# A change to a kernel

A Trainium2 kernel in raw Bass. Each change is traced through the code before it is run; then its result is given, and at the end why.

## The inputs

From the reference program:

~~~python
D_MODEL = 1024
BATCH = 1
SEQ = 256
DEPTH = 1
SSM_EXPAND = 1
D_INNER = SSM_EXPAND * D_MODEL
SSM_HEAD_DIM = 64
SSM_HEADS = D_INNER // SSM_HEAD_DIM
SSM_GROUPS = 4
D_STATE = 128
CONV_K = 4
CONV_DIM = D_INNER + 2 * SSM_GROUPS * D_STATE
SSD_CHUNK = 128
DT_MIN = 1e-3
DT_MAX = 1e-1
NSA_HEAD_DIM = 64
NSA_HEADS = D_MODEL // NSA_HEAD_DIM
NSA_GROUPS = 4
NSA_REP = NSA_HEADS // NSA_GROUPS
NSA_WIDTH = NSA_HEADS * NSA_HEAD_DIM
NSA_KV_WIDTH = NSA_GROUPS * NSA_HEAD_DIM
CMP_BLOCK = 32
CMP_STRIDE = 16
CMP_HIDDEN = 2 * NSA_HEAD_DIM
SEL_BLOCK = 64
SEL_TOPN = 8
WINDOW = 256
Q_BLOCK = 64
N_EXPERTS = 32
TOP_K = 4
D_EXPERT = D_MODEL
SWIGLU_ALPHA = 1.702
SWIGLU_LIMIT = 7.0
NORM_EPS = 1e-5
IN_WIDTHS = (
    D_INNER,
    CONV_DIM,
    SSM_HEADS,
    NSA_WIDTH,
    NSA_KV_WIDTH, NSA_KV_WIDTH,
    NSA_KV_WIDTH, NSA_KV_WIDTH,
    NSA_KV_WIDTH, NSA_KV_WIDTH,
    3 * NSA_HEADS,
    2 * D_MODEL,
)
IN_DIM = int(sum(IN_WIDTHS))
~~~

The reference program's inputs, by name, type and shape:

~~~text
x: float32 [1, 256, 1024]
mix_norm_w: float32 [1, 1024]
w_in: float32 [1, 1024, 7744]
conv_w: float32 [1, 4, 2048]
conv_b: float32 [1, 2048]
dt_bias: float32 [1, 16]
a_log: float32 [1, 16]
d_skip: float32 [1, 16]
ssm_norm_w: float32 [1, 1024]
cmp_pos_k: float32 [1, 32, 64]
cmp_w1_k: float32 [1, 2048, 128]
cmp_w2_k: float32 [1, 128, 64]
cmp_pos_v: float32 [1, 32, 64]
cmp_w1_v: float32 [1, 2048, 128]
cmp_w2_v: float32 [1, 128, 64]
w_branch_ssm: float32 [1, 1024, 1024]
w_branch_nsa: float32 [1, 1024, 1024]
w_out: float32 [1, 1024, 1024]
ffn_norm_w: float32 [1, 1024]
router_w: float32 [1, 1024, 32]
router_b: float32 [1, 32]
w_gate_up: float32 [1, 32, 1024, 2048]
b_gate_up: float32 [1, 32, 2048]
w_down: float32 [1, 32, 1024, 1024]
b_down: float32 [1, 32, 1024]
final_norm_w: float32 [1024]
~~~

## The kernel

This version passes the check below. Parts that the changes do not touch are left out, as marked.

~~~python
from contextlib import ExitStack
import concourse.bass as bass
from concourse import mybir
F32 = mybir.dt.float32
# ... lines 5 to 10 stand in the diff
P = 128
D = 1024
SEQ = 256
T = SEQ // P
KT = D // P
# ... lines 16 to 21 left out
EXPERTS = 32
TOPK = 4
EPS = 1e-5
NEG = -1e30
CAP = 64
RING = 12
STREAM = 4
# ... lines 29 to 39 left out
UNITS = ([("xbc", m) for m in range(8)] + [("small", 0), ("kc", 0), ("vc", 0), ("ks", 0), ("kw", 0),
# ... lines 41 to 43 left out
NU = len(UNITS)
SPLIT_UNITS = [u for u, (kind, _) in enumerate(UNITS) if kind not in ("w1k", "w1v")]
POOL_UNITS = [u for n, u in enumerate(SPLIT_UNITS) if UNITS[u][0] in ("mg", "bs")]
def token_order():
    u = {x: n for n, x in enumerate(UNITS)}
    out = []
    def unit(kind, m=0):
        out.extend([("H", u[(kind, m)]), ("P", u[(kind, m)])])
# ... lines 52 to 90 left out
    for k in range(17):
# ... lines 92 to 102 left out
        if k < 16:
            out.append(("PT", k))
    out += halves + [("LD", 0)]
    for m in range(4):
        unit("bn", m)
        if m >= 1:
# ... lines 109 to 115 stand in the diff
        order.append(token)
        if token[0] == "H" and token[1] in SPLIT_UNITS[1:]:
            i = SPLIT_UNITS.index(token[1]) - 1 + SPLITS
            if i < len(SPLIT_UNITS):
                due.append(("W", SPLIT_UNITS[i]))
# ... lines 121 to 125 left out
def hybrid_block(nc, x, mix_norm_w, w_in, conv_w, conv_b, dt_bias, a_log, d_skip, ssm_norm_w,
# ... lines 127 to 129 left out
    with ExitStack() as ctx:
        def sb(name, shape, dt=F32):
            return ctx.enter_context(nc.sbuf_tensor(name, shape, dt))
        def sem(name):
            return ctx.enter_context(nc.semaphore(name))
        def part(t, off, *dims):
            n = 1
            for d in dims:
                n *= d
            names = "abcde"[:len(dims)]
            rank = len(t.shape) - 1
            flat = t[:] if rank == 1 else t[:].rearrange(
                "p " + " ".join("wxyz"[:rank]) + " -> p (" + " ".join("wxyz"[:rank]) + ")")
            v = flat[:, off:off + n]
            if len(dims) == 1:
                return v
            return v.rearrange("p (" + " ".join(names) + ") -> p " + " ".join(names),
                               **{c: d for c, d in zip(names[1:], dims[1:])})
        def at_place(name, shape, place, dt=F32R):
            return nc.alloc_sbuf_tensor_at(name, shape, dt, offset=place)
        ring_at = -(-nc.sbuf_base // 32) * 32
        ring = sb("ring", [P, RING, SLOT])
        X = sb("X", [P, T, D])
        ht_at = -(-nc.sbuf_base // 32) * 32
        HT = sb("HT", [P, KT, SEQ])
        XC = sb("XC", [P, 16, SEQ])
# ... lines 156 to 160 left out
        XDT = sb("XDT", [P, 3 * D])
        ST = sb("ST", [P, D])
        E = sb("E", [P, 2, 512])
        ec_at = -(-nc.sbuf_base // 32) * 32
        EC = sb("EC", [P, 2, 512])
        CTE = sb("CTE", [P, 2, 512])
# ... lines 167 to 174 stand in the diff
        IDN = sb("IDN", [P, P])
# ... lines 176 to 181 stand in the diff
        IOT = sb("IOT", [P, P])
        EIO = sb("EIO", [P, EXPERTS])
        TH3 = sb("TH3", [P, 3])
# ... lines 185 to 190 left out
        RB = sb("RB", [P, EXPERTS])
# ... lines 192 to 197 left out
        ss = sb("ss", [P, 8])
        HID = sb("HID", [P, 2, GROUPS, 16])
        BDK = sb("BDK", [P, GROUPS, 2, 16])
        AMX = sb("AMX", [P, 3, 4, 4])
# ... lines 202 to 224 left out
        RW_ = part(GM, 0, KT, EXPERTS)
# ... lines 226 to 232 left out
        SP = [part(XDT, 0, 2, 2, 256), part(XDT, 1024, 2, 2, 256), part(TH, 0, 2, 2, 256)]
        PTS = part(XDT, 2048, 2, 512)
        MG = GA[:, :, 0:D]
        H2 = part(XC, 0, T, D)
# ... lines 237 to 243 stand in the diff
        LBU = part(HT, 0, 512)
        ABU = part(HT, 512, 512)
        ATS = part(HT, 1024, 4, P)
        YSB = part(HT, 1536, 512)
# ... lines 248 to 259 stand in the diff
        MX8 = part(QT, 1872, T, 8)
        OH4 = part(XDT, 0, T, TOPK, EXPERTS)
# ... lines 262 to 267 stand in the diff
        psum = ctx.enter_context(nc.psum_tensor("psum", [P, 8, 512], F32))
        ring_full = [sem(f"ring_full{i}") for i in range(STREAM)]
        slot_full = [sem(f"slot_full{i}") for i in range(SLOTS)]
        unit_done = sem("unit_done")
        x_in = [sem(f"x_in{t}") for t in range(T)]
        wl_pool = sem("wl_pool")
        proj_free = [sem(f"proj_free{i}") for i in range(3)]
        (rows_in, small_in, late_in, const_done, dve_own, act_own, pool_own, hn_ready, ht_full,
# ... lines 276 to 281 left out
         pt_act, pt_dve, pv_full, pv_read, mg_ready, mt_full, mt_ready, x2_ready, ss_ready, sq_root,
         h2_ready, h2t_full, h2t_act, h2t_dve, rt_full, lg_ready, mx_ready, te_ready, msk_ready,
# ... lines 284 to 290 stand in the diff
            "ecs_done m_done cte_done y_full y_read st_full st_ready csr_full csr_ready kcp_ready "
            "hid_act hid_full hid_t3 hid_th hid_ready hvr_ready k2_full k2_ready v2_full v2_ready "
            "gy_ready sq_ready gn_full rb_ready yn_ready cs_full cs_sub cs_exp cp_ready cp_full cp_read "
            "sc_full nm_ready ex_done w_ready p_ready pt_full pt_act pt_dve pv_full pv_read mg_ready "
            "mt_full mt_ready x2_ready ss_ready sq_root h2_ready h2t_full h2t_act h2t_dve rt_full "
# ... lines 296 to 302 stand in the diff
            slot_total[u % STREAM] += 16 * loads[u]
            full_at[u] = slot_total[u % STREAM]
        bank_of, freed, uses = {}, {}, [0] * 3
        n = 0
        for u, (kind, _) in enumerate(UNITS):
# ... lines 308 to 314 left out
        def bank(b, *dims, off=0):
            n = 1
            for d in dims:
                n *= d
            v = psum[:, b, off:off + n]
            if len(dims) == 1:
                return v
            names = "abcde"[:len(dims)]
            return v.rearrange("p (" + " ".join(names) + ") -> p " + " ".join(names),
                               **{c: d for c, d in zip(names[1:], dims[1:])})
        NORM_BANKS = (3, 5, 6, 7)
        at_unit = {x: n for n, x in enumerate(UNITS)}
        def taken(eng, kind, m=0):
# ... lines 328 to 336 left out
            def mark(self, ins):
                self.n += 1
                ins.then_inc(self.s, 1)
            def settle(self):
                self.eng.wait_ge(self.s, self.n)
        EX2 = EXPERTS // 2
# ... lines 343 to 348 left out
        def rounds(eng):
            eng.wait_ge(round_ready, 1)
            return eng.value_load(RCI[0:1, 0:1], min_val=EX2 - 1, max_val=4 * EX2 - 1)
        block = ctx.enter_context(nc.Block())
        @block.sync
# ... lines 354 to 366 stand in the diff
                    for hh in range(2):
                        sp.dma_start(DCOL[64 * hh:64 * hh + 64, :], dcol[hh].partition_broadcast(64),
                                     allow_slow_non_contiguous=True).then_inc(small_in, 16)
                    sp.dma_start(W2K[:, 0], cmp_w2_k[0]).then_inc(small_in, 16)
                    sp.dma_start(W2K[:, 1], cmp_w2_k[0]).then_inc(small_in, 16)
                    sp.dma_start(W2V[:], cmp_w2_v[0]).then_inc(small_in, 16)
                    sp.dma_start(RB[:], router_b[0].partition_broadcast(P)).then_inc(small_in, 16)
                if u >= STREAM:
                    if u - STREAM in SPLIT_UNITS:
                        low_ready(sp, SPLIT_UNITS.index(u - STREAM))
                    else:
                        sp.wait_ge(unit_done, u - STREAM + 1)
# ... lines 379 to 446 left out
        def _(pool):
# ... lines 448 to 490 left out
            for kind, k in TOKENS:
# ... lines 492 to 527 left out
                elif kind == "RW":
                    b, nk = k % 3, P * (k // 8 + 1)
                    pool.wait_ge(w_ready, k + 1)
# ... lines 531 to 537 stand in the diff
            own.mark(g.memset(CWP, 0.0))
            own.settle()
            pool.sem_inc(zero_ready, 1)
        @block.tensor
        def _(pe):
            mm = nc.tensor.matmul
            def tr(o, i):
                return nc.tensor.transpose(o, i, IDN[:, :])
            pe.wait_ge(const_done, 1)
            pe.wait_ge(rows_in, 16 * 6)
            tr(bank(4, P), PR[:]).then_inc(par_full, 1)
# ... lines 549 to 556 left out
            def half_unit(u, half):
# ... lines 558 to 577 left out
                for n, (w, src) in enumerate(passes):
                    if w is wl and half == 0:
                        low_ready(pe, i)
                    for k in range(KT):
                        if half == 0 and u == 0 and k % 2 == 0 and n != 1:
                            pe.wait_ge(ht_act if n == 0 else ht_low, k // 2 + 1)
                        if half == 0 and n < 2 and k % 2 == 0 and u == at_unit[("wo", 0)]:
                            pe.wait_ge((mt_ready, mt_low)[n], k // 2 + 1)
                        if feature_major:
                            ins = mm(bank(b, 2, SEQ)[:, half], w[:, k, rows], src[:, k, :],
                                     start=(n == 0 and k == 0), stop=(n == 2 and k == KT - 1))
                        else:
                            ins = mm(bank(b, 2, nco)[:, half], src[:, k, rows], w[:, k, :],
# ... lines 591 to 596 stand in the diff
                elif kind == "P":
                    half_unit(k, 1)
                elif kind == "S1":
# ... lines 600 to 603 left out
                    mm(bank(4, 16, off=32), ONE[:], ADT[:, 0], start=True, stop=True).then_inc(s1_full, 1)
# ... lines 605 to 780 left out
                elif kind == "MT":
                    pe.wait_ge(mg_ready, k + 1)
                    if k >= 2:
                        pe.wait_ge(mt_low, k - 1)
                    for kk in range(2):
                        for t in range(T):
# ... lines 787 to 816 stand in the diff
                    for t in range(T):
# ... lines 818 to 828 stand in the diff
                for k in (2 * j, 2 * j + 1):
                    for c in range(4):
                        at = 2048 * (k % 2) + 512 * c
                        ins = mm(psum[64 * (c % 2):64 * (c % 2) + 64, c // 2, :], XTS[:, k, s],
                                 w[:, at:at + 512], start=False, stop=(k == KT - 1))
                ins.then_inc(unit_done, 1)
# ... lines 835 to 845 left out
            def act_turned(n):
                pe.wait_ge(act_ready, n)
                for jb in range(4):
                    first = 256 * (jb // 2) + jb % 2
# ... lines 850 to 856 left out
            def combine(n, s):
                pe.wait_ge(y_ready, n + 1)
                pe.wait_ge(o_read, n * 2 + 1)
                for t in range(T):
                    for h in range(2):
# ... lines 862 to 879 stand in the diff
                pe.wait_ge(ct_ready, i + 1)
                act_turned(i * 2 + 1)
                gate_up(1, 3, LOOP_SLOT[3], loop_loads(i, 3))
                if not final:
                    pe.wait_ge(o_read, i * 4 + 3)
# ... lines 885 to 888 left out
            with pe.Fori(0, last) as i:
                odd_half(i, False)
# ... lines 891 to 897 stand in the diff
                gate_up(0, 2, LOOP_SLOT[8], loop_loads(i, 8))
# ... lines 899 to 911 left out
        def _(act):
# ... lines 913 to 917 left out
            for w, nrow in rows:
# ... lines 919 to 927 stand in the diff
                act.wait_ge(ring_full[u % STREAM], full_at[u])
                if i >= SPLITS:
                    act.wait_ge(unit_done, SPLIT_UNITS[i - SPLITS] + 1)
                n = KT * (64 if UNITS[u][0] == "small" else 256)
                a(WH[i % SPLITS][:, 0:n], slot_view(u, n), ACT.Copy).then_inc(wh_ready, 1)
            act.wait_ge(par_ready, 1)
            for b in range(4):
                act.wait_ge(ht_full, b + 1)
# ... lines 936 to 939 left out
            act.wait_ge(wh_ready, 1)
            split(1)
            n_th = 0
            for kind, k in TOKENS:
                if kind == "W":
                    split(k)
                elif kind == "LD":
                    act.wait_ge(pv_read, 16)
                    act.wait_ge(unit_done, at_unit[("bs", 3)] + 1)
# ... lines 949 to 964 stand in the diff
                            a(junk[:, 0:1], ss[:, 6:7], ACT.Sqrt)
                    if what in ("w1k", "w1v", "small", "vs", "bs", "bn", "wo"):
                        continue
                    b = bank_of[k]
                    pv = bank(b, 2, SEQ)
                    act.wait_ge(unit_done, k + 1)
                    if what == "xbc":
                        for f in range(2):
                            ch = 2 * m + f
                            ins = a(XC[:, ch], pv[:, f], ACT.Identity, scale=PH[:, 16 + 48 + ch:16 + 49 + ch],
                                    bias=PH[:, ch:ch + 1])
# ... lines 976 to 1066 left out
                elif kind == "SC":
                    b, nk = k % 3, P * (k // 8 + 1)
                    act.wait_ge(nm_ready, k + 1)
                    for hh in range(2):
                        for y in range(2):
                            q = 2 * hh + y
                            ins = a(SP[b][:, hh, y, 0:nk], SP[b][:, hh, y, 0:nk], ACT.Exp,
                                    bias=AMX[:, b, 1, q:q + 1], accum_out=AMX[:, b, 2, q:q + 1])
                    ins.then_inc(ex_done, 1)
                elif kind == "PT":
# ... lines 1077 to 1080 left out
                    a(PTS[:, 0, 0:n], psum[:, 5, 0:n], ACT.Copy).then_inc(pt_act, 1)
                elif kind == "PV":
                    t, j = k // 8, k % 8
                    act.wait_ge(pv_full, k + 1)
                    a(OTH[:, j, P * t:P * t + P], bank(7, P), ACT.Copy).then_inc(ot_high, 1)
# ... lines 1086 to 1089 left out
            act.wait_ge(unit_done, NU)
            for h in range(2):
                act.dma_start(YSB[64 * h:64 * h + EXPERTS], b_down[0][:, 512 * h:512 * h + 512]
                              ).then_inc(bd_in, 16)
# ... lines 1094 to 1118 stand in the diff
            def act_in(n):
                act.wait_ge(at_full, n)
                a(ATS.rearrange("p a b -> p (a b)"), psum[:, 7], ACT.Copy).then_inc(at_ready, 1)
            def down_out(units):
                act.wait_ge(unit_done, units)
                a(YSB, psum[:, 2], ACT.Copy).then_inc(y_ready, 1)
# ... lines 1125 to 1140 stand in the diff
                down_out(units_to(i, 12))
            weights_in(last + 1)
# ... lines 1143 to 1148 left out
            for t in range(T):
                act.wait_ge(final_in, t + 1)
                a(SQX[:, t], X[:, t], ACT.Square, accum_out=ss[:, t:t + 1]).then_inc(ss_ready, 1)
            act.wait_ge(lg_ready, 3)
            a(ss[:, 2:4], ss[:, 0:2], ACT.Sqrt).then_inc(sq_root, 1)
        @block.vector
# ... lines 1155 to 1160 stand in the diff
            dve.wait_ge(ss_ready, 2)
            own.mark(v.tensor_scalar(ss[:, 0:2], ss[:, 0:2], 1.0 / D, EPS, ALU.mult, ALU.add))
            dve.wait_ge(sq_root, 1)
            own.mark(v.reciprocal(ss[:, 4:6], ss[:, 2:4]))
# ... lines 1165 to 1171 stand in the diff
            own.mark(v.tensor_scalar(PH[:, 0:80], PC[:, 16:96], 0.5, None, ALU.mult))
            own.mark(v.tensor_scalar(PH[:, 80:88], PC[:, 8:16], 0.5, None, ALU.mult))
            own.settle()
            dve.sem_inc(par_ready, 1)
            def split(u):
                i = SPLIT_UNITS.index(u)
                dve.wait_ge(wh_ready, i + 1)
                n = KT * (64 if UNITS[u][0] == "small" else 256)
                v.tensor_tensor(WL[i % SPLITS][:, 0:n], slot_view(u, n), WHF[i % SPLITS][:, 0:n], ALU.subtract
                                ).then_inc(wl_ready, 1)
# ... lines 1182 to 1184 left out
            dve.sem_inc(wh_ready, 1)
            v.tensor_tensor(WL[0][:], slot_view(0, SLOT), WHF[0], ALU.subtract).then_inc(wl_ready, 1)
# ... lines 1187 to 1196 left out
            for kind, k in TOKENS:
# ... lines 1198 to 1214 left out
                elif kind == "P":
# ... lines 1216 to 1241 left out
                    elif what == "z":
# ... lines 1243 to 1247 left out
                        dve.sem_inc(proj_free[b], 1)
                        dve.sem_inc(th_used, 1)
                        n_th += 1
                    elif what == "bs":
                        v.scalar_tensor_tensor(out=GA[:, :, 256 * m:256 * m + 256],
                                               in0=GA[:, :, 256 * m:256 * m + 256], scalar=1.0, in1=pv,
                                               op0=ALU.add, op1=ALU.mult).then_inc(proj_free[b], 1)
                    elif what == "bn":
                        ga = GA[:, :, D + 256 * m:D + 256 * m + 256]
                        v.scalar_tensor_tensor(out=ga, in0=ga, scalar=1.0, in1=pv,
                                               op0=ALU.add, op1=ALU.mult).then_inc(proj_free[b], 1)
                        dve.wait_ge(proj_free[b], freed[k] + 1)
# ... lines 1260 to 1265 stand in the diff
                        dve.sem_inc(proj_free[b], 1)
                elif kind == "F":
                    dve.wait_ge(th_ready, n_th + 1)
                    dve.wait_ge(proj_free[bank_of[k]], freed[k] + 1)
# ... lines 1270 to 1462 left out
                elif kind == "PT":
                    n = 2 * P * (k // 8 + 1)
                    dve.wait_ge(pt_full, k + 1)
# ... lines 1466 to 1471 stand in the diff
            v.tensor_scalar(ss[:, 0:2], ss[:, 0:2], 1.0 / D, EPS, ALU.mult, ALU.add).then_inc(lg_ready, 1)
# ... lines 1473 to 1509 stand in the diff
            own.settle()
            for t in range(T):
                own.mark(v.tensor_scalar(RT[:, 5, t, 0:TOPK], RT[:, 2, t, 0:TOPK], RT[:, 4, t, 0:1], None, ALU.mult))
# ... lines 1513 to 1517 left out
            dve.wait_ge(zero_ready, 1)
            for t in range(T):
                for h in range(2):
                    own.mark(v.tensor_reduce(CWP[:, t, h, 0:EXPERTS], OW4[:, t].rearrange("p q e -> p e q"),
# ... lines 1522 to 1559 stand in the diff
                for t in range(T):
                    for s in range(2):
                        v.tensor_scalar(CPR[:, t, s], IOT[:], C2[:, 0, t, s:s + 1], C2[:, 1, t, s:s + 1],
                                        ALU.is_equal, ALU.mult).then_inc(dve_own, 1)
                dve.wait_ge(dve_own, base + 12)
                dve.sem_inc(prep_done, 1)
            def gated(n, units, own_at):
                dve.wait_ge(unit_done, units)
# ... lines 1568 to 1578 left out
            def summed(n):
                for t in range(T):
                    dve.wait_ge(o_full, n * 2 + (t + 1))
                    xo = X[:, t].rearrange("p (a b) -> p a b", a=2)
# ... lines 1583 to 1599 left out
            for t in range(T):
                dve.wait_ge(o_full, last * 4 + (t + 5))
                xo = X[:, t].rearrange("p (a b) -> p a b", a=2)
# ... lines 1603 to 1616 left out
def kernel(**inputs):
# ... lines 1618 to 1623 left out
    for name in _INS:
        a = _np.ascontiguousarray(inputs[name])
        arrays[f"in_{name}_dram"] = a
        args.append(nc.dram_tensor(f"in_{name}_dram", a.shape, _mybir.dt.from_np(a.dtype), kind="ExternalInput").ap())
    args.append(nc.dram_tensor("out_0_dram", (1, 256, 1024), _mybir.dt.float32, kind="ExternalOutput").ap())
# ... lines 1629 to 1631 left out
~~~

## The check

Each version is built for the chip and then run in the instruction-level simulator with its race detector on. The run must end, and the outputs must be finite and agree with the reference within bounds. A version can fail by a data race, a semaphore race, a deadlock, NaN or inf, wrong values, a read of memory that it has not written, or a refusal by the build. The simulator fills memory that was never written with NaN and refuses most reads of bytes that still belong to an earlier tile.

## Change 1, to the kernel above

~~~diff
--- before.py
+++ after.py
@@ -5,6 +5,7 @@
 I32 = mybir.dt.int32
 U32 = mybir.dt.uint32
 F32R = mybir.dt.float32r
+BF16 = mybir.dt.bfloat16
 ALU = mybir.AluOpType
 ACT = mybir.ActivationFunctionType
 AX = mybir.AxisListType
@@ -109,7 +110,12 @@
             out.append(("MT", m - 1))
     out.append(("MT", 3))
     for m in range(4):
-        unit("wo", m)
+        out.append(("H", u[("wo", m)]))
+        if m:
+            out.append(("XX", m - 1))
+        out.append(("P", u[("wo", m)]))
+        if m:
+            out.append(("RM", m - 1))
     order, due = [("W", SPLIT_UNITS[SPLITS - 1])], []
     first, last = out.index(("GR", 0)), out.index(("PT", 15))
     for n, token in enumerate(out):
@@ -167,8 +173,11 @@
         TH = sb("TH", [P, 2, 512])
         VT = sb("VT", [P, 2, T, 256])
         GM = sb("GM", [P, 2, P])
+        qt_at = -(-nc.sbuf_base // 32) * 32
         QT = sb("QT", [P, 8, SEQ])
+        kd_at = -(-nc.sbuf_base // 32) * 32
         KD = sb("KD", [P, 2, GROUPS, SEQ])
+        pr_at = -(-nc.sbuf_base // 32) * 32
         PR = sb("PR", [P, P])
         PC = sb("PC", [P, P])
         PH = sb("PH", [P, 96])
@@ -176,6 +185,7 @@
         UPP = sb("UPP", [P, P])
         UST = sb("UST", [P, P])
         ONE = sb("ONE", [P, P])
+        ONE16 = sb("ONE16", [P, P], BF16)
         CM = sb("CM", [P, 256])
         CMC = sb("CMC", [P, T, 16])
         IOI = sb("IOI", [P, P], I32)
@@ -237,7 +247,11 @@
         H2T = part(XC, 2048, KT, SEQ)
         WFF = part(YV, 0, D)
         WFN = part(YV, 1024, D)
-        BGU = part(KD, 0, 2048)
+        BGF = part(QT, 0, 2048)
+        BG3 = at_place("BG3", [P, 2048], kd_at, BF16)[:]
+        UST16 = at_place("UST16", [P, P], pr_at + 4 * 64, BF16)[:]
+        IDB = part(PR, 0, EXPERTS)
+        WFC = part(PR, 32, KT)
         XTS = part(ZS, 0, KT, 2, CAP)
         SGA = part(ZS, 1024, 512)
         GBU = part(ZS, 1536, 512)
@@ -248,12 +262,12 @@
         CTS = part(QT, 0, 2, T, P)
         SPR = part(QT, 512, T, 2, CAP)
         CPR = part(QT, 768, T, 2, P)
-        OHE = part(QT, 1280, 2, CAP)
+        OHE = at_place("OHE", [P, 2, CAP], qt_at + 4 * 1280, BF16)[:]
         C2 = part(QT, 1408, 2, T, 2)
         SLT = part(QT, 1424, T, EXPERTS)
         CWP = part(QT, 1488, T, 2, CAP)
         CW = CWP[:, :, 0, 0:EXPERTS]
-        MSK = part(QT, 1744, T, EXPERTS)
+        MSK = at_place("MSK", [P, T, EXPERTS], qt_at + 4 * 1744, BF16)[:]
         MFAR = part(XDT, 768, T, EXPERTS)
         junk = part(XDT, 832, 4)
         LG = part(QT, 1808, T, EXPERTS)
@@ -262,6 +276,7 @@
         OW4 = part(XDT, 256, T, TOPK, EXPERTS)
         RT = part(XDT, 512, 16, T, 8)
         SQX = part(XC, 2048, T, D)
+        SQJ = part(XDT, 0, T, 256)
         RJ = part(ring, 0, T, D)
         IX8 = sb("IX8", [P, T, 8], U32)
         RCI = sb("RCI", [P, 1], I32)
@@ -284,7 +299,7 @@
          rk_full, round_ready, cwt_full, final_in, norm_ready, stored, prep_done, xte_full,
          xte_ready, gu_read, ct_full, ct_ready, y_ready, o_full, o_read, g_ready, sig_ready, act_ready,
          at_full, at_ready, zero_ready, cw_ready, gn_read, sq2_ready, bd_in, spr_ready, wh_ready,
-         wl_ready, ys_high, ys_ready, ht_low, mt_low, ot_high) = [sem(n) for n in (
+         wl_ready, ys_high, ys_ready, ht_low, mt_low, ot_high, bg_in, bias_ready, rw_ready, wo_half) = [sem(n) for n in (
             "rows_in small_in late_in const_done dve_own act_own pool_own hn_ready ht_full ht_act "
             "par_full par_ready hv_done th_ready th_used xd_done dt_e dt_w dt_l adt_ready s1_full "
             "cs_ready de_ready xt_full xdt_ready bt_ready xde_ready a_full csb_read gm_ready e_exp "
@@ -296,7 +311,8 @@
             "lg_ready mx_ready te_ready msk_ready rk_full round_ready cwt_full final_in "
             "norm_ready stored prep_done xte_full xte_ready gu_read ct_full ct_ready y_ready o_full "
             "o_read g_ready sig_ready act_ready at_full at_ready zero_ready cw_ready gn_read sq2_ready "
-            "bd_in spr_ready wh_ready wl_ready ys_high ys_ready ht_low mt_low ot_high").split()]
+            "bd_in spr_ready wh_ready wl_ready ys_high ys_ready ht_low mt_low ot_high bg_in bias_ready "
+            "rw_ready wo_half").split()]
         loads = {u: 2 if UNITS[u][0] == "small" else 1 for u in range(NU)}
         full_at, slot_total = {}, [0] * STREAM
         for u in range(NU):
@@ -354,13 +370,12 @@
         def _(sp):
             for t in range(T):
                 sp.dma_start(X[:, t], x[0, P * t:P * t + P]).then_inc(x_in[t], 16)
-            sp.wait_ge(rows_in, 16 * 6)
             def w_cols(w, c0, n):
                 return w[0, :, c0:c0 + n].rearrange("(k p) n -> p k n", p=P)
             first = {"z": OFF_Z, "xbc": OFF_XBC, "q": OFF_Q, "kc": OFF_KC, "vc": OFF_VC, "ks": OFF_KS,
                      "vs": OFF_VS, "kw": OFF_KW, "vw": OFF_VW, "mg": OFF_MG}
             for u, (kind, m) in enumerate(UNITS):
-                if u == 2:
+                if u == STREAM:
                     sp.dma_start(DTB[:], dt_bias[0].partition_broadcast(P)).then_inc(small_in, 16)
                     sp.dma_start(ALG[:], a_log[0].partition_broadcast(P)).then_inc(small_in, 16)
                     dcol = d_skip[0].rearrange("(j two) -> two j", two=2)
@@ -531,7 +546,35 @@
                     v = SP[b][:, :, :, 0:nk]
                     g.tensor_tensor(v, v, AMX[:, b, 3].rearrange("p (h y) -> p h y", h=2).unsqueeze(3)
                                     .to_broadcast([P, 2, 2, nk]), ALU.mult).then_inc(p_ready, 1)
+            pool.wait_ge(late_in, 16 * 4)
+            g.tensor_tensor(RW_, RW_, WFC.unsqueeze(2).to_broadcast([P, KT, EXPERTS]), ALU.mult).then_inc(rw_ready, 1)
+            pool.wait_ge(par_full, 1)
+            pool.wait_ge(ht_full, 1)
+            own.mark(g.tensor_copy(ONE16[:], ONE[:]))
+            own.mark(g.tensor_copy(UST16, UST[:]))
+            own.mark(g.tensor_tensor(IDB[0:96], IDN[0:96, 0:32], IDN[0:96, 32:64], ALU.add))
+            own.settle()
+            own.mark(g.tensor_tensor(IDB[0:96], IDB[0:96], IDN[0:96, 64:96], ALU.add))
+            pool.wait_ge(bg_in, 16 * 3)
+            own.mark(g.tensor_copy(BG3[0:96], BGF[0:96]))
+            own.settle()
+            own.mark(g.tensor_tensor(BGF[0:96], BGF[0:96], BG3[0:96], ALU.subtract))
+            own.settle()
+            own.mark(g.tensor_copy(BG3[32:64], BGF[32:64]))
+            own.mark(g.tensor_copy(BG3[64:96], BGF[64:96]))
+            own.settle()
+            own.mark(g.tensor_tensor(BG3[64:96], BGF[64:96], BG3[64:96], ALU.subtract))
+            own.settle()
+            own.mark(g.tensor_copy(OHE[0:96], IDB[0:96, 0:2].unsqueeze(2).to_broadcast([96, 2, CAP])))
+            own.settle()
+            pool.sem_inc(bias_ready, 1)
+            for m in range(4):
+                cols = slice(256 * m, 256 * m + 256)
+                pool.wait_ge(x2_ready, m + 1 if m < 3 else 5)
+                g.tensor_tensor(H2[:, :, cols], X[:, :, cols], WFF[:, cols].unsqueeze(1).to_broadcast([P, T, 256]),
+                                ALU.mult).then_inc(h2_ready, 1)
             pool.wait_ge(unit_done, NU)
+            pool.wait_ge(h2_ready, 4)
             for r in (32, 96):
                 own.mark(g.memset(YSB[r:r + 32], 0.0))
                 own.settle()
@@ -591,6 +634,13 @@
                                      start=(n == 0 and k == 0), stop=(n == 2 and k == KT - 1))
                 if half == 1:
                     ins.then_inc(unit_done, 1)
+                elif u == at_unit[("wo", 3)]:
+                    ins.then_inc(wo_half, 1)
+            def router(m, t):
+                for kk in range(2):
+                    ins = mm(bank(5 + t, EXPERTS), H2T[:, 2 * m + kk, P * t:P * t + P], RW_[:, 2 * m + kk],
+                             start=(m == 0 and kk == 0), stop=(m == 3 and kk == 1))
+                return ins
             for kind, k in TOKENS:
                 if kind == "H":
                     half_unit(k, 0)
@@ -787,30 +837,42 @@
                             ins = tr(bank(3 + k % 2, 2, T, P)[:, kk, t],
                                      MG[:, t, P * (2 * k + kk):P * (2 * k + kk) + P])
                     ins.then_inc(mt_full, 1)
-            for b in range(4):
-                pe.wait_ge(h2_ready, 2 if b < 2 else 4)
+                elif kind == "XX":
+                    pe.wait_ge(x2_ready, k + 1)
+                    if k == 2:
+                        pe.wait_ge(h2t_act, 1)
+                    for kk in range(2):
+                        for t in range(T):
+                            ins = tr(bank(3 + k % 2, 2, T, P)[:, kk, t],
+                                     X[:, t, P * (2 * k + kk):P * (2 * k + kk) + P])
+                    ins.then_inc(h2t_full, 1)
+                elif kind == "RM":
+                    if k == 0:
+                        pe.wait_ge(rw_ready, 1)
+                    pe.wait_ge(h2t_act, k + 1)
+                    for t in range(T):
+                        router(k, t)
+            for t in range(T):
+                pe.wait_ge(x2_ready, 4 + t)
                 for kk in range(2):
-                    for t in range(T):
-                        ins = tr(bank(3 + b, 2, T, P)[:, kk, t], H2[:, t, P * (2 * b + kk):P * (2 * b + kk + 1)])
+                    ins = tr(bank(4 - t, 2, P)[:, kk], X[:, t, P * (6 + kk):P * (6 + kk) + P])
                 ins.then_inc(h2t_full, 1)
-            pe.wait_ge(late_in, 16 * 4)
-            for t in range(T):
-                for k in range(KT):
-                    if t == 0 and k % 2 == 0:
-                        pe.wait_ge(h2t_dve if k == 4 else h2t_act, (1, 2, 1, 3)[k // 2])
-                    ins = mm(bank(7, EXPERTS, off=EXPERTS * t), H2T[:, k, P * t:P * t + P], RW_[:, k, :],
-                             start=(k == 0), stop=(k == KT - 1))
+            for t in range(T):
+                pe.wait_ge(h2t_dve, t + 1)
+                ins = router(3, t)
             ins.then_inc(rt_full, 1)
+            def bias(s):
+                for c in range(4):
+                    mm(psum[64 * (c % 2):64 * (c % 2) + 64, c // 2, :], OHE[0:96, s],
+                       BG3[0:96, 512 * c:512 * c + 512], start=True, stop=False)
+            pe.wait_ge(bias_ready, 1)
+            bias(0)
             pe.wait_ge(msk_ready, 1)
-            mm(bank(3, EXPERTS), UST[:], MSK[:, 0], start=True, stop=True)
-            mm(bank(3, EXPERTS, off=32), ONE[:], MSK[:, 0], start=True, stop=False)
-            mm(bank(3, EXPERTS, off=32), UST[:], MSK[:, 1], start=False, stop=True)
-            mm(bank(3, EXPERTS, off=64), ONE[:], MSK[:, 0], start=True, stop=False)
-            mm(bank(3, EXPERTS, off=64), ONE[:], MSK[:, 1], start=False, stop=True).then_inc(rk_full, 1)
-            pe.wait_ge(cw_ready, 1)
-            for t in range(T):
-                ins = tr(bank(4, T, P)[:, t], CWP[:, t].rearrange("p a b -> p (a b)"))
-            ins.then_inc(cwt_full, 1)
+            mm(bank(3, EXPERTS), UST16, MSK[:, 0], start=True, stop=True)
+            mm(bank(3, EXPERTS, off=32), ONE16[:], MSK[:, 0], start=True, stop=False)
+            mm(bank(3, EXPERTS, off=32), UST16, MSK[:, 1], start=False, stop=True).then_inc(rk_full, 1)
+            mm(bank(4, EXPERTS), ONE16[:], MSK[:, 0], start=True, stop=False)
+            mm(bank(4, EXPERTS), ONE16[:], MSK[:, 1], start=False, stop=True).then_inc(rk_full, 1)
             def gather(n):
                 pe.wait_ge(spr_ready, n)
                 for k in range(KT):
@@ -818,11 +880,8 @@
                         first = 256 * (k // 2) + k % 2
                         ins = mm(bank(5 + k // 4, P, off=P * (k % 4)), H2[:, t, first:first + 255:2],
                                  SPR[:, t].rearrange("p a b -> p (a b)"), start=(t == 0), stop=(t == T - 1))
-                ins.then_inc(xte_full, 1)
-            def bias(s):
-                for c in range(4):
-                    mm(psum[64 * (c % 2):64 * (c % 2) + 64, c // 2, :], OHE[0:EXPERTS, s],
-                       BGU[0:EXPERTS, 512 * c:512 * c + 512], start=True, stop=False)
+                    if k % 4 == 3:
+                        ins.then_inc(xte_full, 1)
             def gate_up(s, j, slot, loads_n):
                 pe.wait_ge(slot_full[slot], loads_n)
                 w = places[slot]
@@ -862,18 +921,23 @@
                         r = slice(64 * h, 64 * h + 64)
                         ins = mm(psum[:, 3 + 2 * t + h, :], CTS[r, s, t], YSB[r, :], start=True, stop=True)
                     ins.then_inc(o_full, 1)
+            pe.wait_ge(h2_ready, 4)
             gather(1)
-            pe.wait_ge(prep_done, 1)
-            bias(0)
-            pe.wait_ge(xte_ready, 1)
             for j in range(GU_U):
+                pe.wait_ge(xte_ready, 1 if j < 2 else 2)
                 gate_up(0, j, FIRST_SLOT[j], 16)
+                if j == 1:
+                    pe.wait_ge(cw_ready, 1)
+                    for t in range(T):
+                        ins = tr(bank(4, T, P)[:, t], CWP[:, t].rearrange("p a b -> p (a b)"))
+                    ins.then_inc(cwt_full, 1)
             last = rounds(pe)
             def odd_half(i, final):
                 pe.wait_ge(gu_read, i * 2 + 1)
                 bias(1)
                 gate_up(1, 0, LOOP_SLOT[0], loop_loads(i, 0))
                 combine(i * 2, 1)
+                pe.wait_ge(prep_done, i + 1)
                 weights_turned()
                 gate_up(1, 1, LOOP_SLOT[1], loop_loads(i, 1))
                 gate_up(1, 2, LOOP_SLOT[2], loop_loads(i, 2))
@@ -891,7 +955,7 @@
                 pe.wait_ge(gu_read, i * 2 + 2)
                 pe.wait_ge(prep_done, i + 2)
                 bias(0)
-                pe.wait_ge(xte_ready, i + 2)
+                pe.wait_ge(xte_ready, i * 2 + 4)
                 gate_up(0, 0, LOOP_SLOT[6], loop_loads(i, 6))
                 combine(i * 2 + 1, 0)
                 gate_up(0, 1, LOOP_SLOT[7], loop_loads(i, 7))
@@ -919,9 +983,11 @@
                 flat = w[0] if len(w.shape) == 2 else w[0].rearrange("a b -> (a b)")
                 act.dma_start(PR[at:at + nrow, :], flat.rearrange("(a b) -> a b", b=P)).then_inc(rows_in, 16)
                 at += nrow
+            act.wait_ge(dve_own, 1)
+            a(junk[:, 0:1], ss[:, 6:7], ACT.Sqrt)
             act.wait_ge(x_in[0], 16)
             a(part(YV, 0, D), X[:, 0], ACT.Square, accum_out=ss[:, 0:1]).then_inc(ss_ready, 1)
-            act.wait_ge(dve_own, 1)
+            act.wait_ge(dve_own, 2)
             a(ss[:, 2:4], ss[:, 0:2], ACT.Sqrt).then_inc(sq_root, 1)
             def split(u):
                 i = SPLIT_UNITS.index(u)
@@ -949,16 +1015,24 @@
                     act.dma_start(RW_, router_w[0].rearrange("(k p) e -> p k e", p=P)).then_inc(late_in, 16)
                     act.dma_start(WFF, ffn_norm_w[0].partition_broadcast(P)).then_inc(late_in, 16)
                     act.dma_start(WFN, final_norm_w.partition_broadcast(P)).then_inc(late_in, 16)
-                    act.dma_start(BGU[0:EXPERTS, :], b_gate_up[0]).then_inc(late_in, 16)
+                    act.dma_start(WFC, ffn_norm_w[0].rearrange("(k p) -> p k", p=P),
+                                  allow_slow_non_contiguous=True).then_inc(late_in, 16)
+                    for r in (0, 32, 64):
+                        act.dma_start(BGF[r:r + EXPERTS, :], b_gate_up[0]).then_inc(bg_in, 16)
                 elif kind == "YS":
                     act.wait_ge(yn_ready, 1)
                     a(YSH[:], YV[:], ACT.Copy).then_inc(ys_high, 1)
                 elif kind == "P":
                     what, m = UNITS[k]
                     if what == "wo":
-                        act.wait_ge(x2_ready, m + 1)
+                        if m:
+                            act.wait_ge(h2t_full, m)
+                            a(H2T[:, 2 * m - 2:2 * m].rearrange("p a b -> p (a b)"), psum[:, 3 + (m - 1) % 2], ACT.Copy
+                              ).then_inc(h2t_act, 1)
+                            act.wait_ge(sq2_ready, m)
                         for t in range(T):
-                            ins = a(SQX[:, t, 256 * m:256 * m + 256], X[:, t, 256 * m:256 * m + 256], ACT.Square,
+                            act.wait_ge(x2_ready, m + 1 if m < 3 else 4 + t)
+                            ins = a(SQJ[:, t], X[:, t, 256 * m:256 * m + 256], ACT.Square,
                                     accum_out=RT[:, 9, t, m:m + 1])
                         ins.then_inc(sq2_ready, 1)
                         if m == 0:
@@ -1094,25 +1168,16 @@
             act.wait_ge(lg_ready, 1)
             a(ss[:, 2:4], ss[:, 0:2], ACT.Sqrt).then_inc(sq_root, 1)
             a(junk[:, 0:1], ss[:, 6:7], ACT.Exp)
-            for b in (0, 1, 3):
-                act.wait_ge(h2t_full, b + 1)
-                a(H2T[:, 2 * b:2 * b + 2].rearrange("p a b -> p (a b)"), psum[:, 3 + b], ACT.Copy
-                  ).then_inc(h2t_act, 1)
             act.wait_ge(mx_ready, 1)
             for t in range(T):
                 ins = a(RT[:, 2, t, 0:TOPK], MX8[:, t, 0:TOPK], ACT.Exp, bias=RT[:, 1, t, 0:1],
                         accum_out=RT[:, 3, t, 0:1])
             ins.then_inc(te_ready, 1)
-            def tokens_in():
+            def tokens_in(fulls):
                 for b in range(2):
-                    ins = a(XTS[:, 4 * b:4 * b + 4].rearrange("p a b c -> p (a b c)"), psum[:, 5 + b], ACT.Copy)
-                ins.then_inc(xte_ready, 1)
-            act.wait_ge(cwt_full, 1)
-            own.mark(a(CTS[:, 1], bank(4, T, P), ACT.Copy))
-            own.settle()
-            act.wait_ge(zero_ready, 1)
-            act.wait_ge(bd_in, 16 * 2)
-            act.sem_inc(y_ready, 1)
+                    act.wait_ge(xte_full, fulls + (b - 1))
+                    a(XTS[:, 4 * b:4 * b + 4].rearrange("p a b c -> p (a b c)"), psum[:, 5 + b], ACT.Copy
+                      ).then_inc(xte_ready, 1)
             def sigmoid(n):
                 act.wait_ge(g_ready, n)
                 a(SGA, GBU, ACT.Sigmoid, scale=1.702).then_inc(sig_ready, 1)
@@ -1125,16 +1190,20 @@
             def weights_in(n):
                 act.wait_ge(ct_full, n)
                 a(CTS.rearrange("p a b c -> p (a b c)"), psum[:, 7], ACT.Copy).then_inc(ct_ready, 1)
-            act.wait_ge(xte_full, 1)
-            tokens_in()
+            tokens_in(2)
+            act.wait_ge(cwt_full, 1)
+            own.mark(a(CTS[:, 1], bank(4, T, P), ACT.Copy))
+            own.settle()
+            act.wait_ge(zero_ready, 1)
+            act.wait_ge(bd_in, 16 * 2)
+            act.sem_inc(y_ready, 1)
             sigmoid(1)
             last = rounds(act)
             with act.Fori(0, last) as i:
                 weights_in(i + 1)
                 act_in(i * 2 + 1)
                 sigmoid(i * 2 + 2)
-                act.wait_ge(xte_full, i + 2)
-                tokens_in()
+                tokens_in(i * 2 + 4)
                 down_out(units_to(i, 6))
                 act_in(i * 2 + 2)
                 sigmoid(i * 2 + 3)
@@ -1155,6 +1224,7 @@
         def _(dve):
             own = Own(dve, dve_own)
             v = nc.vector
+            own.mark(v.memset(ss[:, 6:7], EPS))
             dve.wait_ge(x_in[1], 16)
             v.tensor_tensor_reduce(part(YV, D, D), X[:, 1], X[:, 1], 1.0, 0.0, ALU.mult, ALU.add, ss[:, 1:2]
                                    ).then_inc(ss_ready, 1)
@@ -1165,7 +1235,6 @@
             own.settle()
             for t in range(T):
                 v.tensor_scalar(HN[:, t], X[:, t], ss[:, 4 + t:5 + t], None, ALU.mult).then_inc(hn_ready, 1)
-            own.mark(v.memset(ss[:, 6:7], EPS))
             dve.wait_ge(par_full, 1)
             own.mark(v.tensor_copy(PC[:], bank(4, P)))
             own.settle()
@@ -1260,6 +1329,8 @@
                         mg = MG[:, :, 256 * m:256 * m + 256]
                         v.tensor_tensor(mg, mg, ga, ALU.add).then_inc(mg_ready, 1)
                     elif what == "wo":
+                        if m == 3:
+                            continue
                         xo = X[:, :, 256 * m:256 * m + 256]
                         v.tensor_tensor(xo, xo, pv, ALU.add).then_inc(x2_ready, 1)
                         dve.wait_ge(x2_ready, m + 1)
@@ -1466,6 +1537,16 @@
                     if k >= 1:
                         dve.wait_ge(pv_full, k)
                     v.tensor_copy(PTS[:, 1, 0:n], psum[:, 6, 0:n]).then_inc(pt_dve, 1)
+            for t in range(T):
+                if t == 0:
+                    dve.wait_ge(wo_half, 1)
+                else:
+                    dve.wait_ge(unit_done, NU)
+                xo = X[:, t, 768:D]
+                v.tensor_tensor(xo, xo, bank(bank_of[NU - 1], T, 256)[:, t], ALU.add).then_inc(x2_ready, 1)
+            for t in range(T):
+                dve.wait_ge(h2t_full, 4 + t)
+                v.tensor_copy(H2T[:, 6:8, P * t:P * t + P], bank(4 - t, 2, P)).then_inc(h2t_dve, 1)
             dve.wait_ge(sq2_ready, 4)
             own.mark(v.tensor_reduce(ss[:, 0:2], RT[:, 9, :, 0:4], AX.X, ALU.add))
             own.settle()
@@ -1473,37 +1554,51 @@
             dve.wait_ge(sq_root, 2)
             own.mark(v.reciprocal(ss[:, 4:6], ss[:, 2:4]))
             own.settle()
-            dve.wait_ge(late_in, 16 * 4)
-            for h in range(2):
-                cols = slice(512 * h, 512 * h + 512)
-                for t in range(T):
-                    v.scalar_tensor_tensor(out=H2[:, t, cols], in0=X[:, t, cols], scalar=ss[:, 4 + t:5 + t],
-                                           in1=WFF[:, cols], op0=ALU.mult, op1=ALU.mult).then_inc(h2_ready, 1)
-            dve.wait_ge(h2t_full, 3)
-            v.tensor_copy(H2T[:, 4:6].rearrange("p a b -> p (a b)"), psum[:, 5]).then_inc(h2t_dve, 1)
+            dve.wait_ge(bias_ready, 1)
             dve.wait_ge(rt_full, 1)
-            own.mark(v.tensor_tensor(LG, bank(7, T, EXPERTS), RB[:].unsqueeze(1).to_broadcast([P, T, EXPERTS]),
-                                     ALU.add))
+            for t in range(T):
+                own.mark(v.scalar_tensor_tensor(out=LG[:, t], in0=bank(5 + t, EXPERTS), scalar=ss[:, 4 + t:5 + t],
+                                                in1=RB[:], op0=ALU.mult, op1=ALU.add))
             own.settle()
             for t in range(T):
                 own.mark(v.max(MX8[:, t], LG[:, t]))
             own.settle()
             for t in range(T):
                 own.mark(v.max_index(IX8[:, t], MX8[:, t], LG[:, t]))
-                own.mark(v.tensor_scalar(RT[:, 1, t, 0:1], MX8[:, t, 0:1], -1.0, None, ALU.mult))
-            own.settle()
-            v.tensor_copy(RT[:, 0], IX8[:]).then_inc(mx_ready, 1)
-            dve.wait_ge(mx_ready, 1)
+            own.settle()
+            own.mark(v.tensor_copy(RT[:, 0], IX8[:]))
+            own.settle()
             for t in range(T):
                 own.mark(v.tensor_tensor(OH4[:, t], EIO[:].unsqueeze(1).to_broadcast([P, TOPK, EXPERTS]),
                                          RT[:, 0, t, 0:TOPK].unsqueeze(2).to_broadcast([P, TOPK, EXPERTS]),
                                          ALU.is_equal))
             own.settle()
             for t in range(T):
-                own.mark(v.tensor_reduce(MSK[:, t], OH4[:, t].rearrange("p q e -> p e q"), AX.X, ALU.add))
+                own.mark(v.tensor_reduce(MSK[:, t], OH4[:, t].rearrange("p q e -> p e q"), AX.X, ALU.max))
             own.settle()
             dve.sem_inc(msk_ready, 1)
             own.mark(v.tensor_scalar(MFAR, MSK, -1e4, 1e4, ALU.mult, ALU.add))
+            v.tensor_scalar(RT[:, 1, :, 0:1], MX8[:, :, 0:1], -1.0, None, ALU.mult).then_inc(mx_ready, 1)
+            own.settle()
+            def gathers(*pairs):
+                for t, s in pairs:
+                    own.mark(v.tensor_scalar(SPR[:, t, s], IOT[:, 0:CAP], SLT[:, t, s:s + 1], ss[:, 4 + t:5 + t],
+                                             ALU.is_equal, ALU.mult))
+            dve.wait_ge(rk_full, 1)
+            own.mark(v.tensor_tensor(SLT, bank(3, T, EXPERTS), MFAR, ALU.add))
+            own.settle()
+            gathers((0, 0), (0, 1), (1, 0), (1, 1))
+            own.settle()
+            dve.sem_inc(spr_ready, 1)
+            dve.wait_ge(rk_full, 2)
+            own.mark(v.tensor_reduce(RT[:, 6, 0, 0:1], bank(4, EXPERTS), AX.X, ALU.max))
+            own.settle()
+            own.mark(v.tensor_scalar(RT[:, 7, 0, 0:3], TH3[:], RT[:, 6, 0, 0:1], None, ALU.is_lt))
+            own.settle()
+            own.mark(v.tensor_reduce(RT[:, 8, 0, 0:1], RT[:, 7, 0, 0:3], AX.X, ALU.add))
+            own.settle()
+            v.tensor_scalar(RCI[:], RT[:, 8, 0, 0:1], float(EX2), float(EX2 - 1), ALU.mult, ALU.add).then_inc(round_ready, 1)
+            dve.sem_inc(o_read, 1)
             dve.wait_ge(te_ready, 1)
             for t in range(T):
                 own.mark(v.reciprocal(RT[:, 4, t, 0:1], RT[:, 3, t, 0:1]))
@@ -1522,38 +1617,21 @@
                                              AX.X, ALU.add))
             own.settle()
             dve.sem_inc(cw_ready, 1)
-            dve.wait_ge(rk_full, 1)
-            own.mark(v.tensor_tensor(SLT, bank(3, T, EXPERTS), MFAR, ALU.add))
-            own.mark(v.tensor_reduce(RT[:, 6, 0, 0:1], bank(3, EXPERTS, off=64), AX.X, ALU.max))
-            own.settle()
-            def gathers(*pairs):
-                for t, s in pairs:
-                    own.mark(v.tensor_scalar(SPR[:, t, s], IOT[:, 0:CAP], SLT[:, t, s:s + 1], None, ALU.is_equal))
-            own.mark(v.tensor_scalar(RT[:, 7, 0, 0:3], TH3[:], RT[:, 6, 0, 0:1], None, ALU.is_lt))
-            gathers((0, 0), (0, 1))
-            own.settle()
-            own.mark(v.tensor_reduce(RT[:, 8, 0, 0:1], RT[:, 7, 0, 0:3], AX.X, ALU.add))
-            gathers((1, 0))
-            own.settle()
-            v.tensor_scalar(RCI[:], RT[:, 8, 0, 0:1], float(EX2), float(EX2 - 1), ALU.mult, ALU.add).then_inc(round_ready, 1)
-            gathers((1, 1))
-            own.settle()
-            dve.sem_inc(spr_ready, 1)
-            dve.sem_inc(o_read, 1)
             def prepare(e0, base, first=False):
                 cols = bass.ds(e0, 2)
                 if first:
-                    dve.sem_inc(dve_own, 4)
+                    dve.sem_inc(dve_own, 5)
                 v.tensor_copy(C2[:, 0], SLT[:, :, cols]).then_inc(dve_own, 1)
                 v.tensor_copy(C2[:, 1], CW[:, :, cols]).then_inc(dve_own, 1)
-                v.tensor_copy(OHE[0:EXPERTS], IDN[0:EXPERTS, cols].unsqueeze(2)
-                              .to_broadcast([EXPERTS, 2, CAP])).then_inc(dve_own, 1)
+                if not first:
+                    v.tensor_copy(OHE[0:96], IDB[0:96, cols].unsqueeze(2).to_broadcast([96, 2, CAP])
+                                  ).then_inc(dve_own, 1)
                 dve.wait_ge(dve_own, base + (7 if first else 3))
                 if not first:
                     for t in range(T):
                         for s in range(2):
-                            v.tensor_scalar(SPR[:, t, s], IOT[:, 0:CAP], C2[:, 0, t, s:s + 1], None,
-                                            ALU.is_equal).then_inc(dve_own, 1)
+                            v.tensor_scalar(SPR[:, t, s], IOT[:, 0:CAP], C2[:, 0, t, s:s + 1], ss[:, 4 + t:5 + t],
+                                            ALU.is_equal, ALU.mult).then_inc(dve_own, 1)
                     dve.wait_ge(dve_own, base + 7)
                     dve.sem_inc(spr_ready, 1)
                 v.tensor_scalar(SLT[:, :, cols], SLT[:, :, cols], float(-CAP), None, ALU.add).then_inc(dve_own, 1)
~~~

### Trace

1. The hunks in order.
 - `BF16` is named. The tokens become H wo, XX m-1, P wo, RM m-1.
 - Places `qt_at`, `kd_at` and `pr_at` are recorded, and `ONE16` is added.
 - `BGF` covers QT, `BG3` lies on KD, and `UST16`, `IDB` and `WFC` lie on PR. `OHE` and `MSK` become bf16. `SQJ` lies on XDT.
 - New semaphores are `bg_in`, `bias_ready`, `rw_ready` and `wo_half`.
 - SP loses its `rows_in` wait, and the small loads move to u == STREAM.
 - Pool scales `RW_`, builds the bf16 bias pieces, and makes H2.
 - PE gets `wo_half`, `router` (banks 5, 6), XX (banks 3, 4), an early `bias(0)`, and rank sums in banks 3 and 4. The gather signals per bank, and the weight transposes move after j == 1.
 - ACT gets an early Sqrt, loads WFC and BGF, copies H2T, squares into SQJ, and has `tokens_in` per bank.
 - DVE moves the EPS memset, adds wo 3 in two halves, copies the last H2T, scales the logits, and reorders routing and `prepare`.

2. Overlays. BG3 takes 2048 × 2 = 4096 bytes of KD's 2·4·256·4 = 8192. PR is 512 bytes: IDB 0–127, WFC 128–159, UST16 256–511. No two of these overlap. Does any write land before PR is transposed? Pool waits `late_in` 64 and `par_full` 1, and ACT writes WFC and BGF after `pv_read` 16, late in the token list. OHE is 256 bytes at float 1280 and MSK 128 bytes at float 1744, both under BGF. OHE is written after the BGF reads settle, and DVE waits `bias_ready` before LG and MSK. Closed.

3. Bias arithmetic. BG3 rows 0–95 receive the rounded bias and BGF the residual. Rows 32–63 keep the rounded residual, and rows 64–95 keep residual minus its rounding. IDB for row 32+e sums the three IDN column blocks and has a one at e. The three rows sum to nearly the full bias. Both matmul operands are bf16 with 96 rows. `bias_ready` comes after the last settle, so the sources are written.

4. Counts at the start of DVE and ACT. The EPS memset gives `dve_own` 1, and the mean-square scale gives 2. ACT waits 1 for the warm Sqrt and 2 for the real one. In `prepare(first)`, 5 + 2 = 7 meets base+7, and the SLT step plus four CPR writes give 12. On later calls 3, then 7, then 12. These agree.

5. The XX transposes. XX 0 uses bank 3, XX 1 bank 4, and XX 2 bank 3 after `h2t_act` 1. RM 1 waits `h2t_act` 2 and RM 2 waits 3. After the tokens, t = 0 writes bank 4 (`x2_ready` 4) and t = 1 writes bank 3 (`x2_ready` 5). Both banks were drained by ACT before those RM waits passed. DVE waits `h2t_full` 4 and 5 after XX has made 3. Separate banks let DVE read bank 4 while PE writes bank 3. Closed.

6. Router and ranks. The two groups in `router` occupy banks 5 and 6, so their start bits do not clear each other. LG reads both after `rt_full`, and the gather overwrites them after `spr_ready`, which follows LG. The first rank signal covers bank 3 and the second bank 4. CWP transposes into bank 4 wait `cw_ready`, which DVE issues after reading bank 4. The gather signals bank 5, then bank 6; ACT waits 1, 2, then 3, 4. `xte_ready` at i = 0 is waited as 4, matching two per gather.

7. Scaling. H2 is now X times WFF, and SPR carries `ss[:, 4+t]`, so gathered tokens are normalised. The router uses RW_ scaled by WFC on unscaled X, then multiplies by `ss`. Values agree. SQJ is rewritten for each m while sums go to separate RT columns. DVE waits `sq2_ready` 4 before OH4 takes the same XDT bytes.

8. The H2 write at `x2_ready` 1 touches parts of XC floats 0–2047 during wo. Whether wo's `src` lies there stands in left-out lines, so no finding rests on it.

9. The last projection. PE runs `H wo3`, which writes `bank(b, 2, nco)[:, half]` with half 0: columns 0–255 of bank b, on 128 partitions. Its last matmul increments `wo_half` to 1. PE then does XX 2, which waits `x2_ready` 3 and `h2t_act` 1, and issues four transposes. Then `half_unit(k, 1)` writes columns 256–511 of the same bank b.

10. DVE at t = 0 waits `wo_half` 1 and reads `bank(bank_of[NU - 1], T, 256)[:, 0]`, columns 0–255 of that bank, on all four quadrants. Is this read ordered before PE's half 1? It increments `x2_ready` to 4, but PE first waits for 4 after all tokens, past `P wo3`. XX 2 asks only for 3, reached by wo 2's add. Is it ordered after half 1? In that loop `unit_done` NU is waited only for t = 1. The printed waits give neither direction an edge. Lines 558–577 of `half_unit` are left out and unchanged, so they do not name `wo_half`; the printed waits supply no order.

11. Do disjoint columns make it safe? By the Trainium skill on PSUM, a TensorE write and a VectorE read collide on the same bank and quadrant even at disjoint columns, and must be guarded by bank. The column split therefore does not help. In time, four transposes separate `wo_half` from the second half's matmuls, while the read streams 256 PSUM columns at about one per cycle, some 270 ns plus fixed cost. An overlap is likely, and a delayed DVE makes it certain. Before the change DVE read wo 3 as one `pv`, like the other wo units; the new code reads it in halves.

12. Remaining places. `bias(0)` writes banks 0 and 1 after PE has waited `h2t_dve` 2, hence after DVE's last wo read. The missing `proj_free` increment for wo 3 has no printed later waiter. Removing SP's `rows_in` wait leaves the PR transpose guarded by PE's own wait.

13. Weighing. Values, counts and overlays close where printed. In the printed lines the DVE read of half 0 of wo 3's bank beside PE's writes of half 1 stays open. The forecast is a PSUM bank conflict reported there; doubt remains over how strictly disjoint columns are judged, and over the unseen source of wo.

Verdict before the run: it fails with a data race (chance of passing: 36 in 100).

### Result

The version passed the check. It also gave the right result on a Trainium2 chip.

## Why change 1 passed

A near version failed with a data race:

~~~text
PsumBankConflict: PSUM bank conflict (core 0): DVE READ(psum) and the earlier PE WRITE(psum) both use PSUM bank 4, partitions 0-31, and nothing orders them: the earlier instruction is PE instruction #2572 and engine DVE is only synchronized with PE instructions through #2570.
Prior Instruction I-3492 :  PE Matmult out=[dt.float32@psum_set+2432:[[4096, 128], [1, 128]]] in=[dt.float32@IDN_set:[[128, 128], [1, 128]], dt.float32@X_set+1920:[[2048, 128], [1, 128]]] start_tensor_calc=True stop_tensor_calc=True is_transpose=True tile_size=(128, 128) tile_position=(0, 0)  update:S[h2t_full]++1
[cut]
~~~

From that version to this one:

~~~diff
--- before.py
+++ after.py
@@ -856,5 +856,5 @@
                 pe.wait_ge(x2_ready, 4 + t)
                 for kk in range(2):
-                    ins = tr(bank(4, 2, T, P)[:, kk, t], X[:, t, P * (6 + kk):P * (6 + kk) + P])
+                    ins = tr(bank(4 - t, 2, P)[:, kk], X[:, t, P * (6 + kk):P * (6 + kk) + P])
                 ins.then_inc(h2t_full, 1)
             for t in range(T):
@@ -1547,5 +1547,5 @@
             for t in range(T):
                 dve.wait_ge(h2t_full, 4 + t)
-                v.tensor_copy(H2T[:, 6:8, P * t:P * t + P], bank(4, 2, T, P)[:, :, t]).then_inc(h2t_dve, 1)
+                v.tensor_copy(H2T[:, 6:8, P * t:P * t + P], bank(4 - t, 2, P)).then_inc(h2t_dve, 1)
             dve.wait_ge(sq2_ready, 4)
             own.mark(v.tensor_reduce(ss[:, 0:2], RT[:, 9, :, 0:4], AX.X, ALU.add))
@@ -1555,4 +1555,5 @@
             own.mark(v.reciprocal(ss[:, 4:6], ss[:, 2:4]))
             own.settle()
+            dve.wait_ge(bias_ready, 1)
             dve.wait_ge(rt_full, 1)
             for t in range(T):
~~~

The place that could most easily have broken is the last transpose of X, done per token tile. PE writes tile 0 with `tr(bank(4 - t, 2, P)[:, kk]` into bank 4 and tile 1 into bank 3. After `dve.wait_ge(h2t_full, 4 + t)`, DVE copies tile 0 while PE may still be writing tile 1. The different banks keep them apart.

In the near version both tiles used bank 4. The message names a PE transpose at 2432 = 2048 + 384 with X offset 1920 = 1024 + 896, which is t = 1, kk = 1. DVE was synchronized only through #2570, and this was #2572. Tile 0's read used other columns, so the message shows that the bank decides. The Trainium skill's PSUM page states the same bank × quadrant rule.

Reuse of the two banks is also covered: RM 2 waits `h2t_act` 3 before the tail transposes start.

The near diff also adds `dve.wait_ge(bias_ready, 1)`, which holds the `LG` write in QT until Pool is done with `BGF`. The message does not concern it.

The half read of wo 3 raised no report, and the chip result was right. The printed lines show no edge that orders it against PE's half 1. The order stands in left-out lines: at token P of wo 3 DVE waits `unit_done` k + 1 = NU before `if m == 3: continue`, so the read comes after those writes.

The trace in hindsight. Steps 10 and 11 carried the wrong forecast. Step 10 quoted `dve.wait_ge(wo_half, 1)` and correctly found no printed edge to `half_unit(k, 1)`. Step 11 then said "An overlap is likely, and a delayed DVE makes it certain". That was assumed without timing the two sides. In the order H, XX, P, PE must first pass `x2_ready` 3 and `h2t_act` 1 and finish four transposes. The read of 256 columns was put at about 270 ns, but no duration was set against it for the transposes. A delayed DVE makes no overlap at all: its read comes after its wait for `unit_done` NU, which PE's half 1 raises.

Step 5 did reach the place of the near failure and closed it rightly with separate banks. The counts of step 4 (7 and 12) and the byte ranges of step 2 recount correctly.

To carry over. When a PSUM transfer is split so that one engine reads the first part while PE writes the next, check that the parts are in different banks or different quadrants, or that a wait orders them. Where no printed wait does, look in the left-out lines for one that the engine passed earlier before calling an overlap certain.
